# A change to a kernel

A Trainium2 kernel in raw Bass for eight cores. Each change is traced through the code before it is run; then its result is given, and at the end why.

## The inputs

From the reference program:

~~~python
D_MODEL = 1024
BATCH = 1
SEQ = 512
DEPTH = 1
N_MEM = 256
EPS = 1e-6
D_RNN = D_MODEL
LRU_BLOCKS = 8
LRU_BLOCK = D_RNN // LRU_BLOCKS
LRU_C = 8.0
CONV_W = 4
FOX_HEADS = 8
FOX_HEAD_DIM = D_MODEL // FOX_HEADS
D_FOX = FOX_HEADS * FOX_HEAD_DIM
Q_BLOCK = 128
MEM_HEADS = 4
MEM_HEAD_DIM = D_MODEL // MEM_HEADS
D_MEMATT = MEM_HEADS * MEM_HEAD_DIM
N_BRANCH = 3
D_FF = 4 * D_MODEL
OFF_LRU = 0
OFF_Q = OFF_LRU + D_RNN
OFF_K = OFF_Q + D_FOX
OFF_V = OFF_K + D_FOX
OFF_MQ = OFF_V + D_FOX
OFF_GATE = OFF_MQ + D_MEMATT
OFF_F = OFF_GATE + N_BRANCH * D_MODEL
N_IN = OFF_F + FOX_HEADS
kernel_name = 'hybrid_rglru_fox_memory_block'
_drawn_inputs = setup_inputs
def setup_inputs(seed: int = 0) -> dict:
    key = jax.random.key(seed)
    ks = jax.random.split(key, 26)
    f32 = jnp.float32
    def nrm(k, shape, fan_in):
        return jax.random.normal(k, shape, f32) * (fan_in ** -0.5)
    def gain(k):
        return 1.0 + 0.02 * jax.random.normal(k, (DEPTH, D_MODEL), f32)
    def small(k, shape):
        return 0.01 * jax.random.normal(k, shape, f32)
    a_c = jax.random.uniform(ks[8], (DEPTH, D_RNN), f32, minval=0.9, maxval=0.999)
    a0 = a_c ** (1.0 / LRU_C)
    lru_lambda = jnp.log(a0) - jnp.log1p(-a0)
    return {
        'x': jax.random.normal(ks[0], (BATCH, SEQ, D_MODEL), f32),
        'mem': jax.random.normal(ks[1], (BATCH, N_MEM, D_MODEL), f32),
        'g_mix_pre': gain(ks[2]),
        'w_in': nrm(ks[3], (DEPTH, D_MODEL, N_IN), D_MODEL),
        'conv_w': nrm(ks[4], (DEPTH, CONV_W, D_RNN), CONV_W),
        'conv_b': small(ks[5], (DEPTH, D_RNN)),
        'w_r': nrm(ks[6], (DEPTH, LRU_BLOCKS, LRU_BLOCK, LRU_BLOCK), LRU_BLOCK),
        'b_r': small(ks[7], (DEPTH, LRU_BLOCKS, LRU_BLOCK)),
        'w_i': nrm(ks[9], (DEPTH, LRU_BLOCKS, LRU_BLOCK, LRU_BLOCK), LRU_BLOCK),
        'b_i': small(ks[10], (DEPTH, LRU_BLOCKS, LRU_BLOCK)),
        'lru_lambda': lru_lambda,
        'b_f': jax.random.uniform(ks[11], (DEPTH, FOX_HEADS), f32, minval=1.0, maxval=6.0),
        'g_mem': gain(ks[12]),
        'w_mem_kv': nrm(ks[13], (DEPTH, D_MODEL, 2 * D_MEMATT), D_MODEL),
        'b_gate': small(ks[14], (DEPTH, N_BRANCH, D_MODEL)),
        'w_pa': nrm(ks[15], (DEPTH, D_RNN, D_MODEL), D_RNN),
        'w_pb': nrm(ks[16], (DEPTH, D_FOX, D_MODEL), D_FOX),
        'w_pc': nrm(ks[17], (DEPTH, D_MEMATT, D_MODEL), D_MEMATT),
        'w_o': nrm(ks[18], (DEPTH, D_MODEL, D_MODEL), D_MODEL),
        'g_mix_post': gain(ks[19]),
        'g_mlp_pre': gain(ks[20]),
        'w_up': nrm(ks[21], (DEPTH, D_MODEL, D_FF), D_MODEL),
        'w_down': nrm(ks[22], (DEPTH, D_FF, D_MODEL), D_FF),
        'g_mlp_post': gain(ks[23]),
    }
def setup_inputs(seed=0):
    import zlib
    import numpy as np
    out = dict(_drawn_inputs(seed))
    spreads = {}
    factors = {'g_mix_pre': 3.254,
     'b_r': 64.0,
     'b_i': 64.0,
     'g_mem': 8.0,
     'b_gate': 24.585,
     'g_mix_post': 10.343,
     'g_mlp_pre': 43.203,
     'g_mlp_post': 61.891,
     'conv_b': 8.0}
    for name, (base, spread) in spreads.items():
        noise = np.random.default_rng([zlib.crc32(name.encode()), seed]).standard_normal(out[name].shape)
        drawn = base * np.exp(spread * noise) if base else spread * noise
        out[name] = __import__('jax').numpy.asarray(drawn.astype(out[name].dtype))
    for name, factor in factors.items():
        out[name] = (out[name] * factor).astype(out[name].dtype)
    return out
~~~

## The kernel

This version passes the check below. Parts that the changes do not touch are left out, as marked.

~~~python
from contextlib import ExitStack
import numpy as np
import concourse.bass as bass
import concourse.mybir as mybir
F32 = mybir.dt.float32
F32R = mybir.dt.float32r
ALU = mybir.AluOpType
ACT = mybir.ActivationFunctionType
AX = mybir.AxisListType
NCORES = 8
P = 128
T = 512
OWN = T // NCORES
NT = T // P
D = 1024
KD = D // P
HALF = D // 2
NM = 256
MT = NM // P
HEADS = 8
MEM_HEADS = 4
CONV_W = 4
# ... lines 23 to 26 left out
OFF_F = 8 * D
FOX_SCALE = float(D // HEADS) ** -0.5
MEM_SCALE = float(D // MEM_HEADS) ** -0.5
MASKED = -1e30
LOG1P_TERMS = (1 / 15, 1 / 13, 1 / 11, 1 / 9, 1 / 7, 1 / 5, 1 / 3)
def four(name):
    return [(name, i) for i in range(4)]
UPS, DOWNS = ("up0", "up1", "up2", "up3"), ("dn0", "dn1", "dn2", "dn3")
BESIDE = four("q")[2:] + four("mq") + four("gc") + four("ga")
BESIDE_LRU = [BESIDE[b:b + 1] if b < 2 else BESIDE[2 * b - 2:2 * b] for b in range(KD)]
# ... lines 37 to 50 stand in the diff
    buffer, since = {}, {}
    for n in numbers:
        buffer[n] = min(free_at, key=lambda b: (free_at[b], b))
        since[n] = free_at[buffer[n]]
        free_at[buffer[n]] = n
    return buffer, since
BUFFER, SINCE = assign(STREAMED, {b: LATE_BUFFERS.get(b, FREE_AT_FIRST) for b in range(18)})
# ... lines 58 to 60 left out
LOAD_ORDER = sorted((n for n in range(len(SLOTS)) if n not in LRU_SLOTS[LRU_RAWS:]), key=lambda n: (SINCE[n], n))
RAW_BUFS = 1 + max(BUFFER.values())
USES = {n: sum(BUFFER[m] == BUFFER[n] for m in BUFFER if m < n) + 1 for n in BUFFER}
GEMMS = ("q", "mq", "gc", "ga", "gb", "pa", "pc", "pb", "wo")
BANK = {g: n % 2 for n, g in enumerate(GEMMS)}
GATES, BRANCHES = ("gc", "ga", "gb"), ("pa", "pc", "pb")
NATS = ("q", "mq", "yc")
NAT_BANK = (2, 3, 7)
WMK_BANK = (4, 5, 6, 7)
WMV_BANK = 4
WK_BANK = (2, 3, 1)
S_BANK = (4, 5, 6, 7)
# ... lines 73 to 75 left out
HID_BANK = (4, 5, 4, 5)
DN_BANK = 1
SUM_BANK, SQUARE_BANK = 6, 7
FILL_BANK = 1
# ... lines 80 to 88 stand in the diff
    STEPS += [("forget", 0)] if _b == 0 else [("lru_gates", _b - 1)]
    STEPS += BESIDE_LRU[_b][:1]
    STEPS += [("soft", 0)] if _b == 0 else []
    STEPS += [("roots", n) for n, batch in enumerate(SCAN_BATCHES) if batch[-1] == _b - 1]
    STEPS += BESIDE_LRU[_b][1:]
# ... lines 94 to 107 stand in the diff
STEPS += four("pb")[1:] + [("branch", "pb")] + four("wo")
STEPS += [("post", 0), ("row_sum", 0), ("row_sum", 1), ("turn_u2", 0)] + four("up0")
for _c, _next in enumerate(("up1", "up2", "dn0", "dn1")):
    if _c == 3:
        STEPS += four("up3")
    STEPS += [("relu", _c)] + four(_next)[:1] + [("hidden", _c)] + four(_next)[1:]
STEPS += four("dn2") + four("dn3") + [("norm_out", 0), ("row_sum", 2)]
GAIN_BANK = 6
TURN_BANK = (4, 2, 6, 4, 2, 2)
# ... lines 117 to 122 stand in the diff
    def __call__(self, ins):
        self.n += 1
        ins.then_inc(self.sem, 1)
        self.eng.wait_ge(self.sem, self.n)
def build_program():
    nc = bass.Bass("TRN2", target_bir_lowering=False)
    dram = lambda name, shape: nc.dram_tensor(name, shape, F32, kind="ExternalInput").ap()
    x_win = dram("x_win", [NT, P, D])
    x_own_in = dram("x_own", [P, HALF])
    mem_rows = dram("mem", [MT, P, D])
# ... lines 133 to 145 stand in the diff
    with ctx:
        KB = 1024
        base = -(-nc.sbuf_base // 32) * 32
        ctx.enter_context(nc.sbuf_tensor("arena", [P, 206 * 256], F32))
        def at(name, kib, shape, dt=F32):
            return nc.alloc_sbuf_tensor_at(name, [P] + shape, dt, offset=base + int(kib * KB))
        def sem(name):
            return ctx.enter_context(nc.semaphore(name))
        RAW, LRU_W, LRU_HI, UT, U, F, PR, XC, XCT, RR, GATE, OWNST, YA, YC, YB, QT, MQT, NAT, MERGED, CONST = (
            0, 64, 72, 80, 112, 128, 160, 168, 170, 174, 176, 182, 184, 186, 188, 190, 192, 194, 198, 200)
        SLOT_AT = [RAW + 8 * b for b in range(8)] + [LRU_W, LRU_HI, U, U + 8, PR, F, F + 8, UT + 24, F + 16, F + 24]
        raw = [at(f"raw{b}", kib, [2 * D]) for b, kib in enumerate(SLOT_AT)]
        LRU_AT = (LRU_W, LRU_W + 4, YC)
        lru_raw = [at(f"lru_raw{b}", kib, [D]) for b, kib in enumerate(LRU_AT)]
        lru_lo = [at(f"lru_lo{b}", kib, [D], F32R) for b, kib in enumerate(LRU_AT)]
        lru_hi = [at(f"lru_hi{b}", LRU_HI + 4 * b, [D], F32R) for b in range(2)]
        uT = at("uT", UT, [2, KD, T], F32R)
        u = at("u", U, [NT, D])
# ... lines 164 to 178 stand in the diff
        mqT = at("mqT", MQT, [KD, OWN])
        qT = at("qT", QT, [KD, OWN])
        wri_raw = at("wri_raw", PR, [KD, 2, P])
        xc = [at(f"xc{n}", kib, [T]) for n, kib in enumerate((XC, XCT + 2))]
        lru_r = at("lru_r", RR, [T])
        RING_AT = [F + 6 * s for s in range(LRU_RING)]
        lru_t = [at(f"lru_t{s}", kib, [T]) for s, kib in enumerate(RING_AT)]
        lru_x = [at(f"lru_x{s}", kib + 2, [T]) for s, kib in enumerate(RING_AT)]
        lru_a = [at(f"lru_a{s}", kib + 4, [T]) for s, kib in enumerate(RING_AT)]
        tri = at("tri", PR, [T])
        head_of = at("head_of", XCT + 2, [T])
        head_of_r = at("head_of_r", XCT + 2, [T], F32R)
        valid_row = at("valid_row", RR, [T])
        c_hi = at("c_hi", XCT, [T], F32R)
        c_lo = at("c_lo", RR, [T], F32R)
        f_row = at("f_row", XCT, [T])
        fox_q = at("fox_q", F, [2, KD, T], F32R)
        fox_p = at("fox_p", PR, [4, T])
        fox_pT = at("fox_pT", F, [2, NT, T], F32R)
        fox_mixed = at("fox_mixed", F + 16, [KD, T])
        gate = at("gate", GATE, [3, HALF])
        ya = at("ya", YA, [KD, OWN])
        yb = at("yb", YB, [KD, OWN])
        yc = at("yc", YC, [KD, OWN])
        prod = nat[1]
        merged = at("merged", MERGED, [HALF])
        x_own = at("x_own_sb", XC, [HALF])
        g_post = at("g_post", OWNST, [HALF])
        g_pre2 = at("g_pre2", MQT, [HALF])
        g_post2 = at("g_post2", YA, [HALF])
        h1 = at("h1", UT, [HALF])
        u2 = at("u2", UT + 2, [HALF])
        branch = at("branch", UT + 4, [HALF])
        u2T = at("u2T", UT + 6, [KD, OWN])
        mg = at("mg", UT + 8, [KD, OWN])
        hidden = at("hidden", UT + 12, [4, KD, OWN])
        relu = nat
# ... lines 216 to 229 stand in the diff
        eps = stat[:, 0, 15:16]
        rows = at("rows", CONST + 4.625, [4, 8])
        ps = ctx.enter_context(nc.psum_tensor("ps", [P, 8, HALF], F32))
        landed = [sem(f"landed{b}") for b in range(RAW_BUFS)]
# ... lines 234 to 237 left out
        g_mix_landed, g_mix_spread, g_mix_ready, g_mem_landed, params_landed, bias_landed = (
            sem("g_mix_landed"), sem("g_mix_spread"), sem("g_mix_ready"), sem("g_mem_landed"), sem("params_landed"), sem("bias_landed"))
        consts_ready, eps_ready = sem("consts_ready"), sem("eps_ready")
# ... lines 241 to 243 left out
        nat_ready, nat_turned, nat_used = sem("nat_ready"), sem("nat_turned"), sem("nat_used")
# ... lines 245 to 247 left out
        mem_q_hi, mem_q_lo = sem("mem_q_hi"), sem("mem_q_lo")
# ... lines 249 to 255 left out
        scan_t, scan_a, scan_xa, scan_root, scan_in, scanned, ya_ready = (
            sem("scan_t"), sem("scan_a"), sem("scan_xa"), sem("scan_root"), sem("scan_in"), sem("scanned"), sem("ya_ready"))
# ... lines 258 to 281 left out
        def heads_view(bank):
            return ps[:, bank].rearrange("p (k n) -> p k n", n=OWN)
# ... lines 284 to 292 left out
        def _(sp):
            def load(n):
# ... lines 295 to 311 left out
                elif b in (16, 17) and USES[n] == 1:
                    sp.wait_ge(*used("wv", 3))
# ... lines 314 to 328 left out
            sp.dma_start(y_out, branch[:]).then_inc(stored, 16)
            sp.wait_ge(stored, 16)
        @block.gpsimd
# ... lines 332 to 338 stand in the diff
                            pattern=[[-1, P]], channel_multiplier=1).then_inc(consts_ready, 1)
            q = slice(0, OWN)
            link(G.memset(pair[:], 0.0))
            for h in range(2):
                half = pair[:, h * OWN:(h + 1) * OWN]
                for b in (0, -OWN):
                    link(G.affine_select(out=half, in_=half, compare_op=ALU.not_equal, fill=1.0, base=b,
                                         pattern=[[-1, OWN]], channel_multiplier=1))
            link(G.memset(causal[q], 0.0))
            G.affine_select(out=causal[q], in_=causal[q], compare_op=ALU.is_ge, fill=MASKED, base=0,
                            pattern=[[-1, OWN]], channel_multiplier=1).then_inc(consts_ready, 1)
            def spread(dst, row, landed_sem):
                for h in range(2):
                    half = row[:, h * HALF:(h + 1) * HALF]
                    pool.dma_start(dst[h * OWN:(h + 1) * OWN], half.partition_broadcast(OWN)[:, 0]).then_inc(landed_sem, 16)
            for name, i in STEPS:
                if (name, i) == ("lru", 0):
                    pool.wait_ge(xc_begun, 1)
                    pool.dma_start(g_mem_all[:], gains["g_mem"].partition_broadcast(P)[:, 0]).then_inc(g_mem_landed, 16)
                    for g in GATES:
                        b = "abc".index(g[1])
                        spread(gate[:, GATES.index(g)], b_gate_in[b:b + 1], bias_landed)
                elif name == "roots":
                    for b in SCAN_BATCHES[i]:
# ... lines 363 to 365 left out
                        G.tensor_tensor(lru_x[s][:], lru_x[s][:], lru_t[s][:], ALU.mult).then_inc(scan_in, 1)
                elif name == "mem_scores":
# ... lines 368 to 370 left out
                    pool.dma_start(valid_row[0:HEADS], valid_row_in).then_inc(valid_landed, 16)
# ... lines 372 to 377 left out
                    G.affine_select(out=head_of[0:HEADS], in_=head_of[0:HEADS], compare_op=ALU.is_ge, fill=0.0,
                                    base=OWN - 1, pattern=[[-1, T]], channel_multiplier=OWN).then_inc(fox_consts, 1)
                elif name == "u_hl" and i == NT - 1:
                    pool.wait_ge(fs_done, 4)
                    link(G.tensor_copy(u_hl[:, 0, i], u[:, i]))
                    G.tensor_tensor(u_hl[:, 1, i], u[:, i], u_hl[:, 0, i].bitcast(F32), ALU.subtract).then_inc(u_hl_lo_pool, 1)
                elif (name, i) == ("gate", "gb"):
                    pool.wait_ge(*used("gb", 3))
# ... lines 386 to 389 left out
        def _(act):
            A = nc.scalar.activation
            link = Link(act, act_link)
            def split(b):
# ... lines 394 to 396 left out
                A(lru_hi[b % 2][:], lru_raw[b % LRU_RAWS][:], ACT.Copy).then_inc(lru_w_hi, 1)
            def norm(n):
                src = u[:, X_TILE[n]] if n < NT else mem_in[:, n - NT]
# ... lines 400 to 402 left out
                if n == NT:
                    act.wait_ge(nat_turned, 1)
                A(squares[:] if n < NT else ps[:, 2:4].rearrange("p b n -> p (b n)"), src, ACT.Square, accum_out=stat[:, 0, n:n + 1]).then_inc(norm_sum, 1)
# ... lines 406 to 408 left out
                A(stat[:, 2, n:n + 1], stat[:, 0, n:n + 1], ACT.Sqrt, scale=1.0 / D, bias=eps).then_inc(norm_std, 1)
            def high(n):
                bank = TURN_BANK[n]
                src = ps[:, bank:bank + 2].rearrange("p b (k n) -> p (b k) n", n=P)
# ... lines 413 to 417 left out
                dst = uT[:, 0, :, X_TILE[n] * P:(X_TILE[n] + 1) * P] if n < NT else memT[:, 0, :, (n - NT) * P:(n - NT + 1) * P]
                A(dst, src, ACT.Copy).then_inc(turned_hi, 1)
            def row_norm(n, src, ready, value):
                act.wait_ge(ready, value)
# ... lines 422 to 432 stand in the diff
                    norm(i)
                elif name == "gain":
                    act.wait_ge(g_mix_spread, 1)
                    A(g_mix_all[:], ps[:, GAIN_BANK:GAIN_BANK + 2].rearrange("p b n -> p (b n)"), ACT.Copy).then_inc(g_mix_ready, 1)
                elif name == "split":
                    split(i)
                elif name == "high_low":
                    high(i)
                elif name == "nat" and i != "yc":
                    n = NATS.index(i)
                    act.wait_ge(*used(i, 3))
                    A(nat[n % 2][:], ps[:, BANK[i]], ACT.Copy, scale=(FOX_SCALE, MEM_SCALE)[n]).then_inc(nat_ready, 1)
                elif name == "nat_turn":
                    n = NATS.index(i)
                    act.wait_ge(nat_turned, n + 1)
                    A(chunks((qT, mqT, yc)[n][:]), turned_view(NAT_BANK[n]), ACT.Copy).then_inc(nat_used, 1)
                elif name == "gate":
                    b = GATES.index(i)
                    act.wait_ge(gate_in, b + 1)
                    A(gate[:, b], gate[:, b], ACT.Tanh, scale=0.5).then_inc(gate_ready, 1)
                elif name == "branch" and i == "pb":
                    for h in range(2):
                        act.wait_ge(mg_turned, h + 1)
                        A(chunks(mg[:])[:, 2 * h:2 * h + 2], turned_half(MG_BANK[h]), ACT.Copy, scale=0.5).then_inc(mg_ready, 1)
                elif name == "post":
                    nc.scalar.preload_act_table(ACT.Sqrt)
                    row_norm(0, ps[:, BANK["wo"]], *used("wo", 3))
                    row_norm(1, h1[:], h1_ready, 1)
# ... lines 461 to 467 stand in the diff
                    A(f_row[0:2 * HEADS], ps[0:2 * HEADS, 6], ACT.Copy).then_inc(f_copied, 1)
                elif name == "soft":
                    nc.scalar.preload_act_table(ACT.Exp)
                    act.wait_ge(soft_in, 1)
                    link(A(soft[:, 1], soft[:, 0], ACT.Abs))
                    A(soft[:, 2], soft[:, 1], ACT.Exp, scale=-1.0).then_inc(soft_exp, 1)
                elif name == "lru":
# ... lines 475 to 478 left out
                        act.wait_ge(ri_done, i - 1)
                        act.wait_ge(lru_ix, i - 1)
                    A(xc[i % 2][:], ps[:, 4 + i % 2], ACT.Identity, scale=cols[:, CW + CONV_W - 1, i:i + 1],
# ... lines 482 to 490 stand in the diff
                        A(mem_p[:, b], ps[:, 2, b * NM:(b + 1) * NM], ACT.Exp, bias=rows[:, 1, b:b + 1],
                          accum_out=rows[:, 2, b:b + 1]).then_inc(ms_exp, 1)
                elif name == "mem_hl":
                    act.wait_ge(ms_done, 1)
                    A(mem_hl[:, 0, i], mem_in[:, i], ACT.Copy).then_inc(mem_hl_hi, 1)
                elif name == "mem_turn":
                    act.wait_ge(mt_done, 1)
                    A(mem_pT[:, 0], ps[:, 3].rearrange("p (j n) -> p j n", n=NM), ACT.Copy).then_inc(mt_hi, 1)
                elif name == "mem_mix":
                    act.wait_ge(mm_done, i + 1)
                    A(mem_mixed[:, 2 * i:2 * i + 2], mixed_view(i), ACT.Copy).then_inc(mm_ready, 1)
                elif name == "lru_gates":
# ... lines 503 to 508 left out
                    if i >= LRU_RING:
                        act.wait_ge(ya_ready, i - LRU_RING + 1)
# ... lines 511 to 513 left out
                    A(lru_r[:], ps[:, 6], ACT.Tanh, scale=0.5, bias=cols[:, BR, i:i + 1]).then_inc(r_tanh, 1)
                    A(lru_x[s][:], ps[:, 7], ACT.Tanh, scale=0.5, bias=cols[:, BI, i:i + 1]).then_inc(lru_gated, 1)
                    act.wait_ge(r_tanh, i + 1)
                    A(lru_a[s][:], lru_r[:], ACT.Exp, scale=slope[:, 1, i:i + 1], bias=slope[:, 1, i:i + 1]).then_inc(scan_a, 1)
                    A(lru_t[s][:], lru_r[:], ACT.Tanh, scale=slope[:, 0, i:i + 1], bias=slope[:, 0, i:i + 1]).then_inc(scan_t, 1)
                elif name == "roots":
                    nc.scalar.preload_act_table(ACT.Sqrt)
                    for b in SCAN_BATCHES[i]:
                        act.wait_ge(scan_t, b + 1)
                        A(lru_t[b % LRU_RING][:], lru_t[b % LRU_RING][:], ACT.Sqrt, scale=0.25).then_inc(scan_root, 1)
# ... lines 524 to 527 left out
                elif name == "wk":
                    if i == 0:
                        act.wait_ge(*used("wmv", 3))
                    for h in (2 * i, 2 * i + 1):
                        act.wait_ge(*((slot_used, number + 1) if h % 2 else (fox_q_done, i + 1)))
                        A(fox_q[:, 0, :, h * OWN:(h + 1) * OWN], heads_view(WK_BANK[h % 3]), ACT.Copy).then_inc(fox_q_hi, 1)
# ... lines 534 to 537 left out
                elif name == "u_hl" and i < NT - 1:
                    act.wait_ge(fs_done, 4)
                    A(u_hl[:, 0, i], u[:, i], ACT.Copy).then_inc(u_hl_hi, 1)
                elif name == "prob_turn":
                    act.wait_ge(ft_done, i + 1)
                    A(fox_pT[:, 0, :, i * P:(i + 1) * P], ps[:, S_BANK[i]].rearrange("p (j n) -> p j n", n=P),
                      ACT.Copy).then_inc(ft_hi, 1)
                elif name == "mix" and i % 2 == 0:
                    act.wait_ge(mix_done, i + 1)
                    A(fox_mixed[:, i], ps[:, 4 + i % 4], ACT.Copy).then_inc(mix_a, 1)
                elif name == "yb":
                    act.wait_ge(yb_turned, i + 1)
                    A(chunks(yb[:])[:, i], ps[:, S_BANK[i], HALF // 2:HALF // 2 + P].rearrange("p (s n) -> p s n", n=OWN),
                      ACT.Copy).then_inc(yb_ready, 1)
                elif name == "turn_u2":
                    for h in range(2):
                        act.wait_ge(u2_turned, h + 1)
                        A(chunks(u2T[:])[:, 2 * h:2 * h + 2], turned_half(U2_BANK[h]), ACT.Copy).then_inc(u2T_ready, 1)
                elif name == "hidden":
                    act.wait_ge(hid_turned, i + 1)
                    A(chunks(hidden[:, i]), turned_view(HID_BANK[i]), ACT.Square).then_inc(hid_ready, 1)
        @block.vector
        def _(dve):
            V = nc.vector
            link = Link(dve, dve_link)
            def low(hi_sem, value, dst, src, hi, lo_sem):
                dve.wait_ge(hi_sem, value)
                V.tensor_tensor(dst, src, hi.bitcast(F32), ALU.subtract).then_inc(lo_sem, 1)
            def norm(n):
                x = u[:, X_TILE[n]] if n < NT else mem_in[:, n - NT]
                gain, there, value = (g_mix_all, g_mix_ready, 1) if n < NT else (g_mem_all, g_mem_landed, 16)
# ... lines 569 to 575 left out
            def high_low(n):
                src = turned_bank(n)
                dst, t = (uT, X_TILE[n]) if n < NT else (memT, n - NT)
# ... lines 579 to 594 left out
            def gate_sum(g):
# ... lines 596 to 598 left out
                V.tensor_tensor(gate[:, b], gate[:, b], ps[:, BANK[g]], ALU.add).then_inc(gate_in, 1)
# ... lines 600 to 612 left out
            def post():
                dve.wait_ge(late_landed, 16 * 7)
                rstd = row_rstd(0)
                link(V.scalar_tensor_tensor(out=branch[:], in0=ps[:, BANK["wo"]], scalar=rstd, in1=g_post[:], op0=ALU.mult,
                                            op1=ALU.mult))
                V.tensor_tensor(h1[:], branch[:], x_own[:], ALU.add).then_inc(h1_ready, 1)
# ... lines 619 to 622 left out
            def relu_out(c):
                dve.wait_ge(slot_used, NUMBER[UPS[c], 3] + 1)
# ... lines 625 to 627 left out
            def norm_out():
# ... lines 629 to 631 left out
                V.tensor_tensor(branch[:], branch[:], h1[:], ALU.add).then_inc(y_ready, 1)
# ... lines 633 to 648 left out
            for name, i in STEPS:
# ... lines 650 to 652 left out
                elif name == "split":
                    n = i % LRU_RAWS
                    low(lru_w_hi, i + 1, lru_lo[n][:], lru_raw[n][:], lru_hi[i % 2][:], lru_w_lo)
                elif name == "own":
                    dve.wait_ge(turned, 1)
                    V.tensor_copy(own[:], turned_bank(0)[:, :, P - OWN:P]).then_inc(own_ready, 1)
                elif name == "high_low":
                    high_low(i)
                elif name == "gate":
                    gate_sum(i)
                elif name == "branch":
                    branch_sum(i)
                elif (name, i) == ("nat", "yc"):
                    dve.wait_ge(*used("wmv", 3))
                    dve.wait_ge(nat_turned, 1)
                    V.tensor_copy(nat[0][:].rearrange("p (b n) -> p b n", b=2),
                                  ps[:, WMV_BANK:WMV_BANK + 2, 0:NM]).then_inc(nat_ready, 1)
                elif name == "yb":
                    dve.wait_ge(*used("wv", i))
                    V.tensor_copy(nat[0][:, i * P:(i + 1) * P], ps[:, S_BANK[i], 0:P]).then_inc(yb_nat, 1)
                elif name == "post":
                    post()
                elif name == "relu":
                    relu_out(i)
# ... lines 677 to 683 stand in the diff
                    convolve(i)
                elif name == "soft":
                    link(V.tensor_copy(soft[:, 0, 0:KD], cols[:, LAM]))
                    dve.wait_ge(f_turned, 1)
                    logits = soft[:, 0, KD:NSP].rearrange("p (t h) -> p t h", h=HEADS)
                    parts = ps[:, 7, 0:2 * NT * HEADS].rearrange("p (t w h) -> p t w h", w=2, h=HEADS)
                    link(V.tensor_tensor(logits, parts[:, :, 0], bf[:], ALU.add))
# ... lines 691 to 694 left out
                    link(V.tensor_tensor(soft[:, 6], soft[:, 6], soft[:, 5], ALU.add))
                    V.tensor_tensor(decay[:], soft[:, 6, KD:NSP].rearrange("p (t h) -> p t h", h=HEADS),
                                    valid_col[:].unsqueeze(2).broadcast_to([P, NT, HEADS]), ALU.mult).then_inc(decay_ready, 1)
                    V.tensor_scalar(slope[:, 0], soft[:, 6, 0:KD], LRU_C / 4, None, ALU.mult)
# ... lines 699 to 705 stand in the diff
                    V.tensor_scalar(rows[:, 1, 0:2], rows[:, 0, 0:2], -1.0, None, ALU.mult).then_inc(ms_max, 1)
                    dve.wait_ge(ms_exp, 2)
                    link(V.reciprocal(rows[:, 0, 2:4], rows[:, 2, 0:2]))
                    for b in range(2):
                        V.tensor_scalar(mem_p[:, b], mem_p[:, b], rows[:, 0, 2 + b:3 + b], None, ALU.mult).then_inc(ms_p, 1)
                elif name == "mem_hl":
                    low(mem_hl_hi, i + 1, mem_hl[:, 1, i], mem_in[:, i], mem_hl[:, 0, i], mem_hl_lo)
                elif name == "mem_turn":
                    low(mt_hi, 1, mem_pT[:, 1], ps[:, 3].rearrange("p (j n) -> p j n", n=NM), mem_pT[:, 0], mt_lo)
                elif name == "lru_gates":
# ... lines 716 to 723 left out
                elif name == "states":
                    for b in SCAN_BATCHES[i]:
                        scan(b)
                    for b in SCAN_BATCHES[i]:
                        dve.wait_ge(scanned, b + 1)
                        V.tensor_copy(ya[:, b], lru_t[b % LRU_RING][:, T - OWN:T]).then_inc(ya_ready, 1)
# ... lines 730 to 732 left out
                elif name == "decay":
# ... lines 734 to 741 left out
                    V.tensor_tensor(c_lo[h], valid_row[h], c_hi[h].bitcast(F32), ALU.subtract).then_inc(c_ready, 1)
# ... lines 743 to 763 left out
        def _(pe):
            mm = nc.tensor.matmul
            def product(dst, lhs, rhs, start, stop):
                mm(dst, lhs(0), rhs(0), start=start, stop=False)
                mm(dst, lhs(0), rhs(1), start=False, stop=False)
                return mm(dst, lhs(1), rhs(0), start=False, stop=stop)
            def half_gemm(n, rows_k, bank, first, last):
                pe.wait_ge(*slot_landed(n))
                for kk in range(2):
                    for h in range(2):
                        c = kk * D + h * HALF
                        ins = mm(ps[h * OWN:(h + 1) * OWN, bank], rows_k[:, kk], raw[BUFFER[n]][:, c:c + HALF],
                                 start=first and kk == 0, stop=last and kk == 1)
                ins.then_inc(slot_used, 1)
            def by_halves(bank, k, w, rows_k, start, stop):
                for m in range(2):
# ... lines 780 to 785 stand in the diff
                pe.wait_ge(normed, n + 1)
                if n == 2:
                    pe.wait_ge(g_mix_ready, 1)
                elif n == 3:
# ... lines 790 to 794 left out
                for k in range(KD):
                    ins = nc.tensor.transpose(ps[:, bank + k // 4, (k % 4) * P:(k % 4 + 1) * P],
                                              src[:, k * P:(k + 1) * P], ident[:])
                ins.then_inc(turned, 1)
            def fill(place):
                for _ in range(FILL[place]):
                    mm(ps[:, FILL_BANK, 0:P], ident[:], ident[:], start=True, stop=True)
            def turn_blocks(src, bank, blocks):
                for n, j in enumerate(blocks):
                    ins = nc.tensor.transpose(ps[:, bank, n * P:(n + 1) * P], src[:, j * P:(j + 1) * P], ident[:])
                return ins
            OF_ROWS = {"q": (own, own_ready, 1), "mq": (own, own_ready, 1), "gc": (own, own_ready, 1), "ga": (own, own_ready, 1),
                       "gb": (own, own_ready, 1), "pc": (yc, nat_used, 3), "pa": (ya, ya_ready, KD), "pb": (yb, yb_ready, 2),
                       "wo": (mg, mg_ready, 1)}
            BANK_READ = {"gc": (nat_ready, 1), "ga": (nat_ready, 2), "gb": (gate_in, 1), "pa": (gate_in, 2), "pc": (gate_in, 3),
                         "pb": (merged_ready, 1), "wo": (merged_ready, 2)}
            pe.wait_ge(consts_ready, 3)
            for name, i in STEPS:
                number = NUMBER.get((name, i))
                if name == "wmv":
# ... lines 815 to 821 stand in the diff
                        for h in range(2):
                            for s in range(2):
                                c = kk * D + (2 * s + h) * NM
                                ins = mm(ps[s * OWN:(s + 1) * OWN, WMV_BANK + h, 0:NM], mem_mixed[:, k, 2 * s + h],
                                         raw[BUFFER[number]][:, c:c + NM], start=k == 0, stop=k == KD - 1)
                    ins.then_inc(slot_used, 1)
                elif name in GEMMS:
# ... lines 829 to 832 left out
                            pe.wait_ge(*BANK_READ[name])
                    elif name == "pb" and i == 1:
                        pe.wait_ge(ready, 4)
                    elif name == "wo" and i == 1:
# ... lines 837 to 845 stand in the diff
                    pe.wait_ge(nat_ready, n + 1)
                    if n == 0:
                        pe.wait_ge(turned_lo, 3)
                    elif n == 1:
                        pe.wait_ge(norm_sum, NT + MT)
                    turn_blocks(nat[n % 2], NAT_BANK[n], range(4)).then_inc(nat_turned, 1)
                elif (name, i) == ("branch", "pb"):
# ... lines 853 to 876 left out
                elif name == "forget":
                    pe.wait_ge(wf_lo, 1)
                    for k in range(KD):
                        for w in range(2):
                            ins = mm(ps[0:2 * HEADS, 6], wf[:, k].rearrange("p w h -> p (w h)"), uT[:, w, k],
                                     start=k == 0 and w == 0, stop=k == KD - 1 and w == 1)
                    ins.then_inc(f_done, 1)
                elif name == "soft":
                    pe.wait_ge(f_copied, 1)
                    for t in range(NT):
                        ins = nc.tensor.transpose(ps[:, 7, t * 2 * HEADS:(t + 1) * 2 * HEADS],
                                                  f_row[0:2 * HEADS, t * P:(t + 1) * P], ident[0:2 * HEADS, 0:2 * HEADS])
                    ins.then_inc(f_turned, 1)
                elif name == "wmk":
# ... lines 891 to 897 left out
                    for k in range(KD):
                        for d in range(2):
                            c = d * D + k * P
# ... lines 901 to 911 stand in the diff
                    pe.wait_ge(ms_p, 2)
                    for j in range(MT):
                        for b in range(2):
                            ins = nc.tensor.transpose(ps[:, 3, j * NM + b * P:j * NM + (b + 1) * P],
                                                      mem_p[:, b, j * P:(j + 1) * P], ident[:])
                    ins.then_inc(mt_done, 1)
                elif name == "mem_mix":
# ... lines 919 to 923 left out
                    for kk in range(2):
                        k = 2 * i + kk
                        for j in range(MT):
                            ins = product(ps[:, 2 + i % 2, kk * NM:(kk + 1) * NM], lambda w: mem_hl[:, w, j, k * P:(k + 1) * P],
                                          lambda w: mem_pT[:, w, j], j == 0, j == MT - 1)
                    ins.then_inc(mm_done, 1)
                elif name == "wv":
# ... lines 931 to 986 left out
                elif name == "scores":
# ... lines 988 to 992 left out
                    dst = ps[:, S_BANK[i]]
# ... lines 994 to 997 left out
                    mm(dst[:, T - OWN:T], pair[0:OWN], causal[0:OWN], start=False, stop=True).then_inc(fs_done, 1)
# ... lines 999 to 1014 left out
                elif name == "row_sum":
# ... lines 1016 to 1018 left out
                    mm(ps[:, SUM_BANK, i:i + 1], pair[:], stat[:, 0, 8 + i:9 + i], start=True, stop=True).then_inc(r_total, 1)
# ... lines 1020 to 1031 left out
def columns_of(w):
    return w.reshape(KD, P, 2, 4, P).transpose(3, 1, 2, 0, 4).reshape(4, P, 2 * D)
def kernel(**inputs):
    from concourse.bass_utils import run_bass_kernel_spmd
    a = {name: np.asarray(v) for name, v in inputs.items()}
    x, w_in, w_kv, w_up, w_down = a["x"][0], a["w_in"][0], a["w_mem_kv"][0], a["w_up"][0], a["w_down"][0]
    w_z = lambda off: w_in[:, off:off + D]
    slots = {"mq": rows_of(w_z(OFF_MQ)), "q": rows_of(w_z(OFF_Q)),
             "wmk": rows_of(w_kv[:, :D].T), "wmv": rows_of(w_kv[:, D:]),
             "wk": rows_of(w_z(OFF_K).T), "wv": columns_of(w_z(OFF_V)),
             "pa": rows_of(a["w_pa"][0]), "pb": rows_of(a["w_pb"][0]), "pc": rows_of(a["w_pc"][0]),
             "wo": rows_of(a["w_o"][0])}
    for b, g in enumerate(("ga", "gb", "gc")):
# ... lines 1045 to 1048 left out
    by_block = lambda v: v.reshape(KD, P).T
    table = [by_block(a["conv_w"][0, w]) for w in range(CONV_W)] + [by_block(a["conv_b"][0]), a["b_r"][0].T, a["b_i"][0].T,
                                                                   by_block(a["lru_lambda"][0])]
    same = {
        "mem": a["mem"][0].reshape(MT, P, D),
# ... lines 1054 to 1065 stand in the diff
        end = (core + 1) * OWN
        window = np.zeros((T, D), np.float32)
        window[T - end:] = x[:end]
        valid = np.zeros(T, np.float32)
        valid[T - end:] = 1
# ... lines 1071 to 1078 stand in the diff
~~~

## The check

Each version is built for the chip and then run in the instruction-level simulator with its race detector on. The run must end, and the outputs must be finite and agree with the reference within bounds. A version can fail by a data race, a semaphore race, a deadlock, NaN or inf, wrong values, a read of memory that it has not written, or a refusal by the build. The simulator fills memory that was never written with NaN and refuses most reads of bytes that still belong to an earlier tile.

## Change 1, to the kernel above

~~~diff
--- before.py
+++ after.py
@@ -37,14 +37,15 @@
 SLOTS = four("q")[:2]
 for _b in range(KD):
     SLOTS += [("lru", _b)] + BESIDE_LRU[_b]
-SLOTS += four("wmk") + four("pa") + four("gb") + four("wmv") + four("wk") + four("pc") + four("wv") + four("pb") + four("wo")
+SLOTS += [("gb", 0), ("wmk", 0), ("gb", 1)] + four("wmk")[1:] + [("gb", 2)] + four("pa") + [("gb", 3)]
+SLOTS += four("wmv") + four("wk") + four("pc") + four("wv") + four("pb") + four("wo")
 SLOTS += four("up0") + four("up1") + four("up2") + four("dn0") + four("up3") + four("dn1") + four("dn2") + four("dn3")
 NUMBER = {key: n for n, key in enumerate(SLOTS)}
 LRU_SLOTS = [n for n, key in enumerate(SLOTS) if key[0] == "lru"]
 STREAMED = [n for n, key in enumerate(SLOTS) if key[0] != "lru"]
 STREAM_ROW = {n: j for j, n in enumerate(STREAMED)}
 FREE_AT_FIRST = -1.0
-LATE_BUFFERS = {8: NUMBER["gb", 2] + 0.5, 9: NUMBER["gb", 2] + 0.5, 10: NUMBER["pc", 1] + 0.5, 11: NUMBER["pc", 1] + 0.5,
+LATE_BUFFERS = {8: NUMBER["pa", 3] + 0.5, 9: NUMBER["pa", 3] + 0.5, 10: NUMBER["pc", 1] + 0.5, 11: NUMBER["pc", 1] + 0.5,
                 12: NUMBER["pc", 2] + 0.5, 13: NUMBER["pc", 3] + 0.5, 14: NUMBER["pc", 3] + 0.5, 15: NUMBER["pc", 3] + 0.5,
                 16: NUMBER["wv", 3] + 0.5, 17: NUMBER["wv", 3] + 0.5}
 def assign(numbers, free_at):
@@ -80,9 +81,9 @@
 FILL = {"post": 2, "first_sum": 9, "second_sum": 4, "turned": 4}
 SCAN_BATCHES = ((0, 1), (2, 3), (4, 5), (6, 7))
 LRU_RING = 4
-STEPS = [("gain", 0), ("norm", 0), ("norm", 1), ("turn", 0), ("own", 0), ("norm", 2), ("q", 0), ("turn", 1), ("norm", 3), ("turn", 2)]
-STEPS += [("high_low", 0), ("q", 1), ("turn", 3), ("high_low", 1), ("split", 0), ("high_low", 2), ("high_low", 3), ("params", 0)]
-STEPS += [("split", 1)]
+STEPS = [("norm", 0), ("gain", 0), ("norm", 1), ("turn", 0), ("own", 0), ("norm", 2), ("turn", 1), ("high_low", 0), ("norm", 3)]
+STEPS += [("turn", 2), ("high_low", 1), ("q", 0), ("turn", 3), ("high_low", 2), ("split", 0), ("high_low", 3), ("params", 0)]
+STEPS += [("q", 1), ("split", 1)]
 for _b in range(KD):
     STEPS += [("lru", _b)] + {2: [("nat_turn", "q")], 4: [("nat_turn", "mq")]}.get(_b, [])
     STEPS += [("split", _b + 2)] if _b + 2 < KD else []
@@ -94,14 +95,12 @@
     STEPS += [("states", n) for n, batch in enumerate(SCAN_BATCHES) if batch[-1] == _b - 2]
     STEPS += {1: [("nat", "q")], 2: [("mem_norms", 0)], 3: [("nat", "mq")], 5: [("gate", "gc")],
               7: [("gate", "ga")]}.get(_b, [])
-STEPS += [("turn", 4), ("lru_gates", KD - 1), ("high_low", 4), ("wmk", 0), ("roots", 3), ("states", 3), ("wmk", 1), ("turn", 5), ("high_low", 5)]
-STEPS += four("wmk")[2:]
-STEPS += [("mem_q", i) for i in range(MEM_HEADS)]
-STEPS += [("pa", 0), ("mem_scores", 0)] + four("pa")[1:] + [("mem_hl", 0), ("mem_hl", 1), ("mem_turn", 0), ("branch", "pa")]
-STEPS += four("gb")[:2] + [("mem_mix", 0), ("mem_mix", 1)] + four("gb")[2:3] + [("mem_mix", 2), ("mem_mix", 3)] + four("gb")[3:]
-STEPS += [("gate", "gb"), ("decay", 0)] + four("wmv") + four("wk")[:1] + [("nat", "yc")]
-STEPS += four("wk")[1:2] + [("nat_turn", "yc")] + four("wk")[2:]
-STEPS += [("scores", b) for b in range(4)] + [("pc", 0), ("pc", 1)] + [("u_hl", j) for j in range(NT)]
+STEPS += [("turn", 4), ("high_low", 4), ("lru_gates", KD - 1), ("gb", 0), ("wmk", 0), ("mem_q", 0), ("turn", 5), ("roots", 3), ("gb", 1)]
+STEPS += [("wmk", 1), ("mem_q", 1), ("high_low", 5), ("wmk", 2), ("states", 3), ("wmk", 3), ("mem_q", 2), ("mem_q", 3), ("gb", 2)]
+STEPS += [("mem_scores", 0)] + four("pa")[:3] + [("mem_hl", 0), ("mem_hl", 1), ("mem_turn", 0), ("pa", 3), ("branch", "pa")]
+STEPS += [("mem_mix", i) for i in range(4)] + [("gb", 3), ("gate", "gb"), ("decay", 0)] + four("wmv") + [("wk", 0), ("nat", "yc")]
+STEPS += [("wk", 1), ("nat_turn", "yc"), ("scores", 0), ("wk", 2), ("scores", 1), ("wk", 3), ("scores", 2), ("scores", 3)]
+STEPS += four("pc")[:2] + [("u_hl", j) for j in range(NT)]
 STEPS += [("prob_turn", b) for b in range(3)] + [("pc", 2), ("prob_turn", 3), ("pc", 3)]
 STEPS += [("mix", 0), ("mix", 1), ("branch", "pc")] + [("mix", k) for k in range(2, KD)]
 STEPS += four("wv")[:2] + [("yb", 0)] + four("wv")[2:3] + [("yb", 1)] + four("wv")[3:] + [("yb", 2)] + four("pb")[:1] + [("yb", 3)]
@@ -117,6 +116,7 @@
 X_TILE = (3, 0, 1, 2)
 CW, CB, BR, BI, LAM = 0, 4, 5, 6, 7
 N_COLS = LAM + 1
+N_PARAMS = N_COLS * KD + KD * HEADS + NT * HEADS + 2 * NT + NCORES
 class Link:
     def __init__(self, eng, sem):
         self.eng, self.sem, self.n = eng, sem, 0
@@ -133,13 +133,9 @@
     stream = dram("stream", [len(STREAM_ROW), P, 2 * D])
     lru_w = dram("lru_w", [KD, P, D])
     wri_in = dram("w_ri", [P, 2 * D])
-    wf_in = dram("w_f", [P, KD * HEADS])
-    cols_in = dram("cols", [P, N_COLS * KD])
-    bf_in = dram("b_f", [P, NT * HEADS])
+    params_in = dram("params", [P, N_PARAMS])
     b_gate_in = dram("b_gate", [3, D])
-    valid_col_in = dram("valid_col", [P, NT])
     valid_row_in = dram("valid_row", [HEADS, T])
-    keep_in = dram("keep", [P, NCORES])
     gains = {g: dram(g, [1, D]) for g in ("g_mix_pre", "g_mem", "g_mix_post", "g_mlp_pre", "g_mlp_post")}
     y_out = nc.dram_tensor("y", [P, HALF], F32, kind="ExternalOutput").ap()
     ctx = ExitStack()
@@ -164,15 +160,15 @@
         u_hl = at("u_hl", UT, [2, NT, D], F32R)
         own = at("own", OWNST, [KD, OWN])
         g_mix_all = at("g_mix_all", F, [D])
-        g_mix_row = at("g_mix_row", F + 4, [D])
-        ones = at("ones", F + 12, [P])
+        g_mix_row = at("g_mix_row", F + 4, [HALF])
         g_mem_all = at("g_mem_all", F + 20, [D])
         squares = at("squares", F + 8, [D])
         nat = [at(f"nat{n}", NAT + 2 * n, [HALF]) for n in range(2)]
         mem_in = at("mem_in", F + 24, [MT, D])
         memT = at("memT", LRU_W, [2, KD, NM], F32R)
         mem_hl = at("mem_hl", LRU_W, [2, MT, D], F32R)
-        mem_q = at("mem_q", F, [2, KD, NM], F32R)
+        mem_q_hi_all = at("mem_q_hi_all", F, [KD, NM], F32R)
+        mem_q_lo_half = [at(f"mem_q_lo_half{h}", kib, [KD // 2, NM], F32R) for h, kib in enumerate((F + 8, NAT))]
         mem_mixed = at("mem_mixed", F + 16, [KD, MEM_HEADS, OWN])
         mem_pT = at("mem_pT", PR + 4, [2, MT, NM], F32R)
         mem_p = at("mem_p", XCT, [2, NM])
@@ -216,14 +212,16 @@
         ident = at("ident", CONST, [P])
         pair = at("pair", CONST + 0.75, [P])
         causal = at("causal", CONST + 1.25, [OWN])
-        cols = at("cols_sb", CONST + 1.5, [N_COLS, KD])
-        wf_raw = at("wf_raw", CONST + 2, [KD, HEADS])
+        cols = at("cols_sb", CONST + 5.25, [N_COLS, KD])
+        wf_raw = at("wf_raw", CONST + 5.5, [KD, HEADS])
         wf = at("wf", CONST + 2.25, [KD, 2, HEADS], F32R)
         NSP = KD + NT * HEADS
         soft = at("soft", CONST + 2.75, [7, NSP])
-        bf = at("bf", CONST + 4, [NT, HEADS])
-        valid_col = at("valid_col_sb", CONST + 4.125, [NT])
-        keep = at("keep_sb", CONST + 4.15625, [NCORES])
+        bf = at("bf", CONST + 5.75, [NT, HEADS])
+        valid_col = at("valid_col_sb", CONST + 5.875, [NT])
+        keep = at("keep_sb", CONST + 5.90625, [NCORES])
+        params = at("params", CONST + 5.25, [N_PARAMS])
+        ones = at("ones", CONST + 4.75, [P])
         decay = at("decay", CONST + 4.1875, [NT, HEADS])
         slope = at("slope", CONST + 4.3125, [2, KD])
         stat = at("stat", CONST + 4.375, [4, 16])
@@ -332,7 +330,7 @@
         def _(pool):
             G = nc.gpsimd
             link = Link(pool, pool_link)
-            G.memset(ones[0:1], 1.0).then_inc(consts_ready, 1)
+            G.memset(ones[0:OWN + 1], 1.0).then_inc(consts_ready, 1)
             G.memset(eps, EPS).then_inc(eps_ready, 1)
             link(G.memset(ident[:], 0.0))
             G.affine_select(out=ident[:], in_=ident[:], compare_op=ALU.not_equal, fill=1.0, base=0,
@@ -422,11 +420,10 @@
                 A(ps[:, SQUARE_BANK], src, ACT.Square, accum_out=stat[:, 0, 8 + n:9 + n]).then_inc(r_sum, 1)
                 act.wait_ge(r_total, n + 1)
                 A(stat[:, 2, 8 + n:9 + n], ps[:, SUM_BANK, n:n + 1], ACT.Sqrt, scale=1.0 / D, bias=eps).then_inc(r_std, 1)
+            for h in range(2):
+                act.dma_start(g_mix_row[h * OWN:h * OWN + 1], gains["g_mix_pre"][:, h * HALF:(h + 1) * HALF]).then_inc(g_mix_landed, 16)
             nc.scalar.preload_act_table(ACT.Sqrt)
-            act.dma_start(g_mix_row[0:1], gains["g_mix_pre"]).then_inc(g_mix_landed, 16)
-            for dst, src in ((cols[:].rearrange("p c k -> p (c k)"), cols_in), (wf_raw[:].rearrange("p k h -> p (k h)"), wf_in),
-                             (bf[:].rearrange("p t h -> p (t h)"), bf_in), (valid_col[:], valid_col_in), (keep[:], keep_in)):
-                act.dma_start(dst, src).then_inc(params_landed, 16)
+            act.dma_start(params[:], params_in).then_inc(params_landed, 16)
             for name, i in STEPS:
                 number = NUMBER.get((name, i))
                 if name == "norm":
@@ -461,7 +458,7 @@
                 elif name == "norm_out":
                     row_norm(2, ps[:, DN_BANK], slot_used, NUMBER["dn3", 3] + 1)
                 elif name == "params":
-                    act.wait_ge(params_landed, 16 * 5)
+                    act.wait_ge(params_landed, 16)
                     A(wf[:, :, 0], wf_raw[:], ACT.Copy).then_inc(wf_hi, 1)
                 elif name == "forget":
                     act.wait_ge(f_done, 1)
@@ -482,9 +479,9 @@
                       bias=cols[:, CB, i:i + 1]).then_inc(xc_begun, 1)
                 elif name == "mem_q":
                     if i == 0:
-                        act.wait_ge(ya_ready, KD)
+                        act.wait_ge(ya_ready, KD - 2)
                     act.wait_ge(*used("wmk", i))
-                    A(mem_q[:, 0, :, i * OWN:(i + 1) * OWN], heads_view(WMK_BANK[i]), ACT.Copy).then_inc(mem_q_hi, 1)
+                    A(mem_q_hi_all[:, :, i * OWN:(i + 1) * OWN], heads_view(WMK_BANK[i]), ACT.Copy).then_inc(mem_q_hi, 1)
                 elif name == "mem_scores":
                     act.wait_ge(ms_max, 1)
                     for b in range(2):
@@ -677,7 +674,7 @@
                 elif name == "norm_out":
                     norm_out()
                 elif name == "params":
-                    dve.wait_ge(params_landed, 16 * 5)
+                    dve.wait_ge(params_landed, 16)
                     low(wf_hi, 1, wf[:, :, 1], wf_raw[:], wf[:, :, 0], wf_lo)
                     V.tensor_scalar(cols[:, BR:BI + 1], cols[:, BR:BI + 1], 0.5, None, ALU.mult)
                 elif name == "lru":
@@ -699,7 +696,11 @@
                     V.tensor_scalar(slope[:, 1], soft[:, 6, 0:KD], -LRU_C / 2, None, ALU.mult).then_inc(slope_ready, 1)
                 elif name == "mem_q":
                     c = slice(i * OWN, (i + 1) * OWN)
-                    low(mem_q_hi, i + 1, mem_q[:, 1, :, c], heads_view(WMK_BANK[i]), mem_q[:, 0, :, c], mem_q_lo)
+                    if i == 0:
+                        dve.wait_ge(nat_turned, 2)
+                    for h in range(2):
+                        k = slice(h * KD // 2, (h + 1) * KD // 2)
+                        low(mem_q_hi, i + 1, mem_q_lo_half[h][:, :, c], heads_view(WMK_BANK[i])[:, k], mem_q_hi_all[:, k, c], mem_q_lo)
                 elif name == "mem_scores":
                     dve.wait_ge(ms_done, 1)
                     link(V.reduce_max(rows[:, 0, 0:2], ps[:, 2].rearrange("p (b n) -> p b n", n=NM), axis=AX.X))
@@ -780,6 +781,8 @@
                     ins = mm(ps[m * OWN:(m + 1) * OWN, bank, k * OWN:(k + 1) * OWN], w[:, m * OWN:(m + 1) * OWN], rows_k,
                              start=start, stop=stop)
                 return ins
+            def mem_q_part(w, k):
+                return mem_q_lo_half[k // 4][:, k % 4] if w else mem_q_hi_all[:, k]
             def turn(n):
                 bank = TURN_BANK[n]
                 src = u[:, X_TILE[n]] if n < NT else mem_in[:, n - NT]
@@ -815,7 +818,7 @@
                     pe.wait_ge(*slot_landed(number))
                     pe.wait_ge(mm_ready, i + 1)
                     if i == 0:
-                        pe.wait_ge(mem_q_lo, MEM_HEADS)
+                        pe.wait_ge(mem_q_lo, 2 * MEM_HEADS)
                         pe.wait_ge(mt_lo, 1)
                     for kk in range(2):
                         k = 2 * i + kk
@@ -837,9 +840,10 @@
                         pe.wait_ge(ready, 2)
                     half_gemm(number, rows_t[:, 2 * i:2 * i + 2], BANK[name], i == 0, i == 3)
                 elif name == "gain":
-                    pe.wait_ge(g_mix_landed, 16)
+                    pe.wait_ge(g_mix_landed, 32)
                     for h in range(2):
-                        ins = mm(ps[:, GAIN_BANK + h], ones[0:1], g_mix_row[0:1, h * HALF:(h + 1) * HALF], start=True, stop=True)
+                        r = slice(h * OWN, h * OWN + 1)
+                        ins = mm(ps[:, GAIN_BANK + h], ones[r], g_mix_row[r], start=True, stop=True)
                     ins.then_inc(g_mix_spread, 1)
                 elif name == "nat_turn":
                     n = NATS.index(i)
@@ -901,11 +905,11 @@
                             ins = by_halves(WMK_BANK[i], k, raw[BUFFER[number]][:, c:c + P], mqT[:, 2 * i + d], d == 0, d == 1)
                     ins.then_inc(slot_used, 1)
                 elif name == "mem_scores":
-                    pe.wait_ge(mem_q_lo, MEM_HEADS)
+                    pe.wait_ge(mem_q_lo, 2 * MEM_HEADS)
                     pe.wait_ge(turned_lo, NT + MT)
                     for b in range(2):
                         for k in range(KD):
-                            ins = product(ps[:, 2, b * NM:(b + 1) * NM], lambda w: mem_q[:, w, k, b * P:(b + 1) * P],
+                            ins = product(ps[:, 2, b * NM:(b + 1) * NM], lambda w: mem_q_part(w, k)[:, b * P:(b + 1) * P],
                                           lambda w: memT[:, w, k], k == 0, k == KD - 1)
                     ins.then_inc(ms_done, 1)
                 elif name == "mem_turn":
@@ -1054,12 +1058,10 @@
         "stream": np.stack([slots[name][i] for name, i in SLOTS if name != "lru"]),
         "lru_w": w_z(0).reshape(KD, P, KD, P).transpose(2, 1, 0, 3).reshape(KD, P, D),
         "w_ri": np.stack([a["w_r"][0], a["w_i"][0]]).transpose(2, 1, 0, 3).reshape(P, 2 * D),
-        "w_f": w_in[:, OFF_F:].reshape(KD, P, HEADS).transpose(1, 0, 2).reshape(P, KD * HEADS),
-        "cols": np.concatenate(table, axis=1),
-        "b_f": np.tile(a["b_f"], (P, NT)),
         "b_gate": a["b_gate"][0],
         **{g: a[g] for g in ("g_mix_pre", "g_mem", "g_mix_post", "g_mlp_pre", "g_mlp_post")},
     }
+    table += [w_in[:, OFF_F:].reshape(KD, P, HEADS).transpose(1, 0, 2).reshape(P, KD * HEADS), np.tile(a["b_f"], (P, NT))]
     same = {name: np.ascontiguousarray(v) for name, v in same.items()}
     in_maps = []
     for core in range(NCORES):
@@ -1071,8 +1073,8 @@
         before = np.zeros(NCORES, np.float32)
         before[NCORES - core:] = 1
         in_maps.append({**same, "x_win": window.reshape(NT, P, D), "x_own": np.concatenate(np.split(x[end - OWN:end], 2, axis=1)),
-                        "valid_col": np.ascontiguousarray(valid.reshape(NT, P).T),
-                        "valid_row": np.tile(valid, (HEADS, 1)), "keep": np.tile(before, (P, 1))})
+                        "params": np.concatenate(table + [valid.reshape(NT, P).T, np.zeros((P, NT), np.float32), np.tile(before, (P, 1))], axis=1),
+                        "valid_row": np.tile(valid, (HEADS, 1))})
     nc = build_program()
     r = run_bass_kernel_spmd(nc, in_maps, core_ids=list(range(NCORES)))
     return np.concatenate([np.concatenate(np.split(r.results[core]["y"], 2), axis=1) for core in range(NCORES)])[None]
~~~

### Trace

1. Hunks in order.
 - SLOTS and LATE_BUFFERS: gb pieces are spread among wmk and pa; buffers 8 and 9 count as free at pa3+0.5.
 - First STEPS: norm 0 before gain, high_low 0 and 1 earlier, q 0 and q 1 later.
 - Second STEPS: the tail is reordered; scores 0 and 1 move between wk pieces; mem_scores moves before pa 0.
 - N_PARAMS and five DRAM inputs merged into `params`.
 - g_mix_row is halved onto partitions 0 and 64; mem_q becomes a hi tile plus two lo halves (F+8 and NAT).
 - cols, wf_raw, bf, valid_col and keep move to CONST+5.25 onward; ones moves to CONST+4.75.
 - memset of `ones[0:OWN + 1]`; ACT DMAs; params_landed 16; ya_ready KD-2; DVE low in two halves with nat_turned 2; mem_q_lo 8; g_mix_landed 32; host packing.

2. Bytes of params. cols is 64 floats, 5.25 to 5.5 KiB. wf_raw is 64, to 5.75. bf is 32, to 5.875. valid_col is 4, to 5.890625, plus 4 padding floats, to 5.90625. keep is 8, to 5.9375. N_PARAMS = 64+64+32+8+8 = 176 floats = 704 bytes, ending at 5.9375. CONST is 200, so the end is 205.9375 of 206 KiB, 64 bytes inside the arena. ones takes 4.75 to 5.25; rows [4,8] is 128 bytes from 4.625, ending at 4.75. Nothing overlaps.

3. Host packing. table gives 8x8 columns, then w_f (P,64), `np.tile(a["b_f"], (P, NT))` on (1,8) giving (P,32), then valid (P,4), zeros (P,4), keep (P,8): 176 in matching order. The `table +=` line stands before the core loop, and `table + [...]` makes a new list for each core. The inputs mix C and transposed layouts; numpy resolves that conflict to C order. The padding is written, so no byte is unset.

4. Gain. Two ACT DMAs each add 16 to g_mix_landed; 32 is the full total, so both have landed. g_mix_row is F+4 to F+6, clear of g_mix_all (F to F+4) and squares (F+8 to F+12). The matmuls use ones[0:1] and ones[64:65] with rows of the same partitions; both partitions are set by the memset of 65 partitions. Row tiles 0 and 64 write banks 6 and 7 separately, so the row-tile bank conflict does not arise. `pe.wait_ge(consts_ready, 3)` covers ones, ident and causal. Turn 2 reuses banks 6 and 7 behind `pe.wait_ge(g_mix_ready, 1)`.

5. Does the early order lock? ACT: norm 0, gain, norm 1, norm 2, high 0, norm 3, high 1. PE: gain, turn 0, turn 1, turn 2, q 0, turn 3. DVE: norm 0, norm 1, own, norm 2, low 0, norm 3, low 1. Gain on PE needs only DMAs and constants. High 0 needs turned 1, from normed 1, from g_mix_ready, which ACT gives second. Turn 3 needs normed 4; DVE reaches norm 3 after low 0, which needs turned 1 and turned_hi 1. There is no cycle.

6. slot_used counting. PE consumes gb0, wmk0, gb1, wmk1, wmk2, wmk3, gb2, pa0..3, gb3, wmv, wk, pc: exactly SLOTS. Each `slot_used, NUMBER+1` value keeps its meaning. gb accumulates in bank 0 and pa in bank 1; between gb0 and gb3 the printed uses are banks 2 to 7 and 1. gb0 waits gate_in 1, pa0 gate_in 2, pc0 gate_in 3, all from earlier DVE steps.

7. Buffers 8 and 9 cover 64 to 80 KiB, the bytes of memT and mem_hl, free after mem_mix 3. A slot with SINCE pa3+0.5 is loaded after every slot up to pa3, since SINCE of n is below n. PE needs none later than pa3 to reach mem_mix 3, so SP blocking there cannot starve it. The wait itself is in a left-out line.

8. mem_q placement. Hi is 8*256*4 = 8 KiB at F to F+8; lo half 0 is 4 KiB, F+8 to F+12. Ring slots are F+6s: 0 and 1 cover F to F+12, last used by blocks 4 and 5. ya_ready 6 means blocks 0 to 5 are finished; states 2 runs in loop trip 7, earlier than mem_q 0. Blocks 6 and 7 use F+12 to F+24, disjoint.

9. Does mem_mixed (F+16 to F+24) now overwrite blocks 6 and 7 still in use? The old ACT wait on ya_ready 8 is gone. ACT writes mem_mixed after mm_done; PE issues mem_mix after pa 0, whose OF_ROWS entry is `(ya, ya_ready, KD)`. The i == 0 wait line is left out, but OF_ROWS and the `ready, 4` companion for pb show its form. PE passes it before mm_done, so ACT inherits the order.

10. Lo half 1 lies on nat[0] and nat[1]. DVE waits nat_turned 2, so PE has read q and mq; those ACT writes preceded them. The next writer of nat[1] is prod in branch pc: DVE has already waited `ms_done, 1`, after PE's last read of the halves. nat yc writes nat[0] on DVE after that wait too.

11. Lo counts: 4 heads times 2 halves is 8, matching both waits of `2 * MEM_HEADS`. Trip i=0, h=1: k=4:8, c=0:64; source, hi and dst are all [P,4,64]. Trip i=3: c=192:256. `mem_q_part(w, k)`: k=7 gives half 1, index 3. Types stay F32R. DVE reads each bank only after ACT's Copy of that bank.

12. Tail order. ACT: high 4, gates 7, mem_q 0, roots 3, mem_q 1, high 5, mem_q 2, 3. DVE: low 4, gates 7, mem_q 0, 1, low 5, states 3, mem_q 2, 3. PE: turn 4, gates 7, gb0, wmk0, turn 5, gb1, wmk1, wmk2, wmk3, gb2, mem_scores, pa0. States 3 needs roots 3, which needs wmk0 only; pa0 needs ya_ready 8 from states 3. It is acyclic on the printed lines. high_low 4 before gates 7 writes memT over lru weights, but turned 5 comes after PE's lru 7, and MATMULs complete in program order by the Trainium skill's TensorE page.

13. mem_scores before pa 0 takes away PE's own wait on ya_ready 8 ahead of ms_done. Successors: mem_p at XCT, mem_hl at LRU_W, valid_row at RR, head_of at XCT+2. lru_r was read by ACT before mem_q hi, xc1 by DVE before the lows; valid_row and head_of are written by Pool, whose waits there are in left-out lines and unchanged.

14. Late DMAs: pool waits used gb 3 before the gain rows go onto OWNST, MQT and YA. gb3 still follows q, mq, gc, ga, wmk, gb and pa, the printed readers of mqT, own and ya up to there.

15. Scores 0 now runs after wk 1. Its columns are heads 0 and 1, made by wk 0; scores 1 uses heads 2 and 3, made by wk 1; scores 3 follows wk 3. Banks 4 to 7 against WK_BANK 2, 3, 1 do not meet. PE's wait for fox_q is in a left-out line: a wait for all eight heads would lock, a per-block wait would not. It is unchanged and cannot be read; no fault is charged.

16. `params_landed` gets one increment of 16, and both waits ask for 16. ACT and DVE then touch wf_raw and cols, different bytes.

17. Weighing: no printed line fails. The riskiest new access is ACT's mem_mixed write with only ya_ready 6 waited on ACT, closed by pa's `ya_ready, KD` on PE before mm_done. The residual doubt is a hang at scores 0. A pass is expected.

Verdict before the run: it passes the check (chance of passing: 80 in 100).

### Result

The version read memory that it had not written, or went out of bounds.

~~~text
RuntimeError: Attempt to read data for sbuf tensor wf_raw_136 (id: 100) accessed memory that's potentially conflicting with
  - params_142 (line 147, 
~~~

## Trying a fix

The message refuses a read through `wf_raw_136` (id 100) because its bytes conflict with `params_142`; the cut `line 147` belongs to params. The change allocates `params` at CONST+5.25 for 704 bytes, and also allocates `wf_raw` at CONST+5.5 for 256 bytes, inside it. The only load is `act.dma_start(params[:], params_in)`, so the bytes belong to `params` when the params step reads `wf_raw[:]`, whatever the semaphore says. Before the change each tensor had its own load. `cols`, `bf`, `valid_col` and `keep` carry the same slip and would follow. The repair must make the reads name the tensor that was loaded. Views of `params` at floats 0, 64, 128, 160 and 168 do that for all five, keep the single load, and leave every byte in place.

~~~diff
--- before.py
+++ after.py
@@ -213,13 +213,13 @@
         pair = at("pair", CONST + 0.75, [P])
         causal = at("causal", CONST + 1.25, [OWN])
-        cols = at("cols_sb", CONST + 5.25, [N_COLS, KD])
-        wf_raw = at("wf_raw", CONST + 5.5, [KD, HEADS])
+        params = at("params", CONST + 5.25, [N_PARAMS])
+        cols = params[:, 0:64].rearrange("p (c k) -> p c k", k=KD)
+        wf_raw = params[:, 64:128].rearrange("p (k h) -> p k h", h=HEADS)
         wf = at("wf", CONST + 2.25, [KD, 2, HEADS], F32R)
         NSP = KD + NT * HEADS
         soft = at("soft", CONST + 2.75, [7, NSP])
-        bf = at("bf", CONST + 5.75, [NT, HEADS])
-        valid_col = at("valid_col_sb", CONST + 5.875, [NT])
-        keep = at("keep_sb", CONST + 5.90625, [NCORES])
-        params = at("params", CONST + 5.25, [N_PARAMS])
+        bf = params[:, 128:160].rearrange("p (t h) -> p t h", h=HEADS)
+        valid_col = params[:, 160:164]
+        keep = params[:, 168:168 + NCORES]
         ones = at("ones", CONST + 4.75, [P])
         decay = at("decay", CONST + 4.1875, [NT, HEADS])
~~~

Load and reads now name one tensor. The views count 64, 64, 32, 4 and 8 floats, with keep at 168 after four floats of padding, as the host packs them; the end stays at float 176. The halving of `cols` and the copy of `wf_raw` touch different bytes. The views are access patterns, so a left-out line that needs a tensor handle could fail. The reordered steps have not yet been run past this point, and a hang or race there remains possible. Chance of passing: 80 in 100.

The patched version passed the check.

The run confirms that reading all five names as views of `params` satisfies the simulator, and that the reordered steps pass its check; it was not run on a chip. Addresses, loads, waits and values stay the same, so the patch quiets the check on a program that does what it did. No order is added and no part of the change is lost. That `keep` carries the same slip rests on left-out lines, since no printed line reads it.

## Why change 1 failed

The rule comes from the stated check and the message: most reads through one tensor are refused where another tensor over the same bytes was written last.

A chip has only addresses. The packing put the right floats at each address, and `act.wait_ge(params_landed, 16)` waits for the single DMA's full count, which the Trainium skill's DMA page makes the sign that data has landed. So only the checker objects (not run on a chip).

The trace in hindsight. Step 2 went wrong. It summed `params` and its five parts as one layout and ended "Nothing overlaps", although all six were separate `at(...)` allocations and `params` covered the other five. Step 3's "no byte is unset" is right about addresses, but does not show that a write under `params` counts for the other names. Step 16 checked the semaphore and the bytes that ACT and DVE touch, not which tensor was written.

The lines that the change removed showed the difference: their loop loaded `cols[:]`, `wf_raw[:]`, `bf[:]`, `valid_col[:]` and `keep[:]` each under its own name. Asking who writes `wf_raw` under that name before `A(wf[:, :, 0], wf_raw[:], ACT.Copy)` would have found no printed line.

Step 16 was also loose: DVE reads `wf_raw` as well, in `low(wf_hi, 1, wf[:, :, 1], wf_raw[:], ...)`, so the engines do share bytes there; both only read them. The byte sum, 704 bytes ending at CONST+5.9375 KiB, was right.

Step 17's "no printed line fails" was false, and it named ACT's `mem_mixed` write as the riskiest new access instead of the reads of `params`' bytes under other names. The residual doubt about a hang at scores 0 did not materialise: the patched version keeps that order.

To carry over. When several loads are merged into one DMA into a new tensor allocated over the old ones, check that each reader uses a view of the tensor that was written; matching addresses alone do not satisfy this simulator.
